# A change to a kernel

A Trainium2 kernel in Tile for eight cores. Each change is traced through the code before it is run; then its result is given, and at the end why.

## The inputs

From the reference program:

~~~python
D_MODEL = 2048
BATCH = 1
SEQ = 128
DEPTH = 1
DEC_BATCH = 1
DEC_SEQ = 512
PAST_LEN = 256
GRID_W = 64
D_MIX = D_MODEL
D_CHUNK = D_MIX // 2
D_SSM = D_MIX - D_CHUNK
CHUNK = 128
CHUNK_HEADS = 8
CHUNK_HEAD_DIM = D_CHUNK // CHUNK_HEADS
SSM_GROUP = 16
N_SSM_GROUPS = D_SSM // SSM_GROUP
SSM_STATE = 64
D_IN = 2 * D_CHUNK + D_SSM
D_FF = 4 * D_MODEL
N_MOD = 6
EPS = 1e-6
DT_MIN = 1e-3
DT_MAX = 1e-1
kernel_name = "hybrid_chunkmlp_s5_prefix_diffusion_step"
_first_inputs = setup_float32
_narrow_inputs = setup_float32
~~~

The reference program's inputs, by name, type and shape, before any split over the cores:

~~~text
x_prompt: bfloat16 [1, 128, 2048]
x_sample: bfloat16 [1, 512, 2048]
state_ssm: bfloat16 [1, 1, 2, 2, 64, 64]
c: bfloat16 [1, 2048]
c_ctx: bfloat16 [2048]
w_ada: bfloat16 [1, 2048, 12288]
b_ada: bfloat16 [1, 12288]
g_pre_mix: bfloat16 [1, 2048]
w_in: bfloat16 [1, 2048, 3072]
chunk_w_s: bfloat16 [1, 8, 128, 128]
chunk_b_s: bfloat16 [1, 8, 128]
chunk_g_v: bfloat16 [1, 1024]
ssm_lam_re: bfloat16 [1, 2, 64, 64]
ssm_lam_im: bfloat16 [1, 2, 64, 64]
ssm_log_dt: bfloat16 [1, 2, 64]
ssm_b_re: bfloat16 [1, 2, 64, 64, 16]
ssm_b_im: bfloat16 [1, 2, 64, 64, 16]
ssm_c_re: bfloat16 [1, 2, 64, 16, 64]
ssm_c_im: bfloat16 [1, 2, 64, 16, 64]
ssm_d: bfloat16 [1, 1024]
w_glu: bfloat16 [1, 1024, 1024]
b_glu: bfloat16 [1, 1024]
g_out_a: bfloat16 [1, 1024]
g_out_b: bfloat16 [1, 1024]
w_out: bfloat16 [1, 2048, 2048]
g_post_mix: bfloat16 [1, 2048]
g_pre_ffn: bfloat16 [1, 2048]
w_ff1: bfloat16 [1, 2048, 8192]
w_ff2: bfloat16 [1, 8192, 2048]
g_post_ffn: bfloat16 [1, 2048]
~~~

## The kernel

This version passes the check below. Parts that the changes do not touch are left out, as marked.

~~~python
import math
import ml_dtypes
import numpy as np
import concourse.bass as bass
from concourse import mybir
AF = mybir.ActivationFunctionType
OP = mybir.AluOpType
AX = mybir.AxisListType
BF = mybir.dt.bfloat16
F32 = mybir.dt.float32
G8 = [list(range(8))]
ALL = ("core_a", "core_b", "hbm")
EPS = 1e-6
D = 2048
TWO_PI = 2.0 * math.pi
MAGIC = 12582912.0
def input_shard_spec():
    return {
        "x_prompt": (None, ALL, None),
        "x_sample": (None, ALL, None),
        "state_ssm": (None, None, None, None, ALL, None),
        "c": (None, ALL),
# ... lines 23 to 38 left out
def _consts():
# ... lines 40 to 49 left out
    mb = np.concatenate([ms[::-1], mp[::-1]])
    row = np.concatenate([e, mf, mb])[None, :]
    cst = np.repeat(row, 128, 0).astype(np.float32)
    p = np.arange(128)
    ident = np.eye(128, dtype=np.float32)
    ssum = (p[:, None] % 16 == np.arange(16)[None, :]).astype(np.float32)
    jsum = (p[:, None] // 8 == p[None, :] // 8).astype(np.float32)
    mats = np.concatenate([ident, ssum, jsum], -1).astype(ml_dtypes.bfloat16)
    return r_emb.astype(ml_dtypes.bfloat16), c_emb.astype(ml_dtypes.bfloat16), cst, mats
MAP = {}
for _i in range(4):
    MAP["wo%d" % _i] = 16 * _i
    MAP["wf1_%d" % _i] = 80 + 8 * _i
    MAP["wf2_%d" % _i] = 8 * _i
for _i in range(6):
    MAP["wada%d" % _i] = 80 + 8 * _i
MAP.update(Cc1=41, Cc0=43.8125, dia=30.375, pr1=145, pr0=142.5, ri2g=140, h21=184.25, h20=182.75, hg1=162.25, hg0=152, cstt=31, allp2x=187, xt=0, post=4, xp=12, xsq=16, hl0=20, hl1=21.25, allp0=22.5, matst=24.5, hx=26, Bc=41,
           tB0=32, tB1=36, tC0=32, tC1=36.5, tC2=108, tC3=112.5, ang=41, angt=43.8125, qe=46.75, tb=47.25, ea=56,
           BT=48, angc=56, csn=58.8125, Cz=59.5, CT=60.5, bld=62, cld=62.5, badr=63, vrow=63.25, srow=63.5,
           wglu=64, Sb=80, Rr=82.5, tr0=85, tr1=86.25, tr2=87.5, tr3=88.75, Gt=90, H=92.5,
           win=128, allp2=187, allp3=180, rt=144, Ec=146.5, Es=147.75, uaT=149, vT=150.25,
           ggm=140, s2x=142.5, sh2x=145, ggf=147.5,
           xg0=152, xg1=162, hg=152, v2=141, vh=153.25, zt=154.5, yal=155.75, fsa=177.5, yg=160, tfr=180, wsT=142.25,
           BTT=172, CE=180, Kl=189, hT=128,
           zb=128, sig=130.5, wv=131.75, sqa=133, sqb=134.25, tmpa=135.5, yw=164, sqm=166.5,
# ... lines 75 to 79 left out
def kernel(tc, ins, outs):
    nc = tc.nc
    o_prompt, o_sample, o_state = outs
    V, A, P, T = nc.vector, nc.scalar, nc.gpsimd, nc.tensor
# ... lines 84 to 91 left out
    with es:
# ... lines 93 to 96 left out
        def ps(shape, dt=F32):
            return psp.tile(shape, dt, tag="b", name="b")
        def pt(shape, dt, name):
            if name in MAP:
                return bigp.tile(shape, dt, name=name, offset=int(MAP[name] * 1024))
            return pp.tile(shape, dt, name=name)
        def bcast(out, in_, pat):
            with tc.collective(replica_groups=G8, shared_outs=[out], sems=1) as cc:
                (r,) = cc.sems
                inc = cc.remote_dma_broadcast_einops(out, in_, remote_sem=r, repeat=pat)
                trig = cc.last_trigger
                cc.wait_inc(r, inc, acquire=[out])
            return trig.ins if hasattr(trig, "ins") else trig
        def bcast2(make, outs_, pat):
            trigs = []
            with tc.collective(replica_groups=G8, shared_outs=outs_, sems=len(outs_)) as cc:
                incs = []
                for h, (o_, r) in enumerate(zip(outs_, cc.sems)):
                    incs.append(cc.remote_dma_broadcast_einops(o_, make(h), remote_sem=r, repeat=pat))
                    trigs.append(cc.last_trigger)
                for o_, r, inc in zip(outs_, cc.sems, incs):
                    cc.wait_inc(r, inc, acquire=[o_])
            return [t_.ins if hasattr(t_, "ins") else t_ for t_ in trigs]
        def a2a2(outs_, ins_, pat):
            with tc.collective(replica_groups=G8, shared_outs=outs_, sems=len(outs_)) as cc:
                incs = [cc.remote_dma_broadcast_einops(o_, i_, remote_sem=r, rearrange=pat)
                        for o_, i_, r in zip(outs_, ins_, cc.sems)]
                for o_, r, inc in zip(outs_, cc.sems, incs):
                    cc.wait_inc(r, inc, acquire=[o_])
        def a2a(out, in_, pat):
            with tc.collective(replica_groups=G8, shared_outs=[out], sems=1) as cc:
                (r,) = cc.sems
                inc = cc.remote_dma_broadcast_einops(out, in_, remote_sem=r, rearrange=pat)
                trig = cc.last_trigger
                cc.wait_inc(r, inc, acquire=[out])
            return trig.ins if hasattr(trig, "ins") else trig
        bulk = []
        SYNC = mybir.DependencyInfo(mybir.DependencyClass.Sync, mybir.DependencyReason.DATA)
        def load(out, in_, after=(), depth=2):
            i_ = nc.sync.dma_start(out=out, in_=in_).ins
            for a_ in after:
                tc.add_manual_dep(i_, a_.name, SYNC, reason="the send goes first")
            if len(bulk) >= depth:
                tc.add_manual_dep(i_, bulk[-depth].name, SYNC, reason="few loads in flight")
            bulk.append(i_)
        ident = pt([128, 128], BF, "ident")
        ssum = pt([128, 16], BF, "ssum")
        jsum = pt([128, 128], F32, "jsum")
        ones = pt([128, 128], BF, "ones")
        epst = pt([128, 1], F32, "epst")
        xT = pt([128, 16, 80], BF, "xT")
        vecs = pt([128, 96], F32, "vecs")
        modm = pt([128, 96, 2], F32, "modm")
        ya = pt([128, 8, 80], BF, "ya")
        yb = pt([128, 8, 80], BF, "yb")
        d_x1 = nc.dram_tensor("d_x1", [80, D], BF)
        d_gg = nc.dram_tensor("d_gg", [2, D], F32)
        V.memset(ones[:], 1.0)
        V.memset(epst[:], EPS)
        if True:
            def t1(shape, dt, name):
                return pt(shape, dt, name)
            def nt(shape, name, dt=F32):
                return t1([128] + shape, dt, name)
            xt = t1([80, D], BF, "xt")
            xp = t1([80, D], BF, "xp")
            post = t1([64, D], BF, "post")
            matst = t1([128, 272], BF, "matst")
            cstt = t1([128, 9 + 160], F32, "cstt")
            csl = t1([128, 2, 2], BF, "csl")
            wada = [t1([128, 2, D], BF, "wada%d" % j) for j in range(6)]
# ... lines 168 to 174 left out
            dmy = t1([128, 1], F32, "dmy")
            def dummy(func):
                A.activation(dmy[:], epst[:], func)
            dummy(AF.Exp)
            wa = ins["w_ada"][0].rearrange("(k p) n -> p k n", p=128)
            def load_ada(j, after=()):
                for k in range(2):
                    load(wada[j][:, k], wa[:, k, j * D:(j + 1) * D], after if k == 0 else (), depth=2 if j < 2 else 3)
# ... lines 183 to 213 left out
            wi = ins["w_in"][0].rearrange("(k p) (s n) -> p k s n", p=128, s=3)
            def load_win(s, after=()):
                for kq in range(4):
                    load(win[:, 4 * kq:4 * kq + 4, s, :], wi[:, 4 * kq:4 * kq + 4, s, bass.ds(pid * 128, 128)], after if kq == 0 else (), depth=3)
# ... lines 218 to 223 left out
            BT = nt([2, 2, 8, 128], "BT", BF)
            Kl = nt([15, 128], "Kl", BF)
            CE = nt([2, 2, 9, 128], "CE", BF)
            sc = t1([128, 2, 2], BF, "sc")
            V.tensor_copy(ident[:], matst[:, 0:128])
            V.tensor_copy(ssum[:], matst[:, 128:144])
            V.tensor_copy(jsum[:], matst[:, 144:272])
            def warm(n):
                pwm = ps([128, 128])
                for _ in range(n):
                    T.matmul(pwm[:], ones[:], ones[:], start=True, stop=True)
            V.tensor_copy(srow[0:8, :].rearrange("d (g p) -> d g p", g=2), ldt[:].unsqueeze(2).to_broadcast([8, 2, 64]))
            pb = ps([128, 40], BF)
            T.transpose(pb[:], srow[:], ident[0:40, 0:40])
            prm = t1([128, 40], F32, "prm")
            V.tensor_copy(prm[:], pb[:])
# ... lines 240 to 264 left out
            def square(h):
                A.activation(xsq[:, 1024 * h:1024 * h + 1024], xp[:, 1024 * h:1024 * h + 1024], AF.Square, accum_out=xss[:, h:h + 1])
# ... lines 267 to 270 left out
            warm(40)
            def ada(j0, j1):
                n = (j1 - j0) * 16
                pm = ps([128, n, 2])
                for j in range(j1 - j0):
                    for k in range(2):
                        for q in range(16):
                            T.matmul(pm[:, 16 * j + q, :], wada[j0 + j][:, k, 128 * q:128 * q + 128], sc[:, k, :],
                                     start=(j == 0 and k == 0 and q == 0), stop=(k == 1), skip_group_check=True)
                part = t1([128, n, 2], F32, "part%d" % j0)
                V.tensor_copy(part[:], pm[:]) if j0 == 0 else A.activation(part[:], pm[:], AF.Copy)
                allp = t1([128, 8, n, 2], F32, "allp%d" % j0)
                tg_ = bcast(allp[:], part[:], "R p n c -> S p R n c")
                return allp, n, tg_
            def ada_sum(j0, j1, allp, n, tg_=None):
                tot = t1([128, n, 2], F32, "tot%d" % j0)
                V.tensor_reduce(tot[:], allp[:].rearrange("p r n c -> p n c r"), AX.X, OP.add)
                V.tensor_tensor(modm[:, j0 * 16:j1 * 16, :], tot[:], bad[:, j0 * 16:j1 * 16].unsqueeze(2).to_broadcast([128, n, 2]), OP.add)
            th = nt([8], "th")
            V.tensor_tensor(th[:], lim, dt_[:], OP.mult)
            def frac(dst, src, tmp):
                V.tensor_scalar(tmp, src, MAGIC, MAGIC, OP.add, OP.subtract)
                V.tensor_tensor(dst, src, tmp, OP.subtract)
# ... lines 294 to 308 left out
            xms = t1([80, 1], F32, "xms")
            V.tensor_tensor(xms[:], xss[:, 0:1], xss[:, 1:2], OP.add)
            V.tensor_scalar(xms[:], xms[:], 1.0 / D, EPS, OP.mult, OP.add)
            xri = t1([80, 1], F32, "xri")
            xr_ = P.tensor_tensor(xri[:], xms[:], mh[0:80, 0:1], OP.pow).ins
            for m_ in (BT, CE, Kl):
                tc.add_manual_dep(P.memset(m_[:].bitcast(F32), 0.0).ins, xr_.name, SYNC, reason="the norm goes first")
            V.tensor_tensor(ang[:], ang[:], angt[:], OP.subtract)
            ada0 = ada(0, 2)
            bad = t1([128, 96], F32, "bad")
            pb = ps([128, 96], BF)
            T.transpose(pb[:], badr[:], ident[0:96, 0:96])
            V.tensor_copy(bad[:], pb[:])
            pb = ps([128, 90], BF)
            T.transpose(pb[:], vrow[:], ident[0:90, 0:90])
            V.tensor_copy(vecs[:, 0:90], pb[:])
            def vec(nm, n):
                return vecs[:, off[nm]:off[nm] + n]
            dia = t1([80, 80], BF, "dia")
# ... lines 328 to 337 left out
            for h in (1, 0):
                for k in range(8):
                    kk = h * 8 + k
                    T.transpose(pxt[h][:, k, :], xp[:, kk * 128:(kk + 1) * 128], ident[0:80, 0:80])
            V.tensor_scalar(csn[:, 0], sh[:, :, 0:9], -2.0, 1.0, OP.mult, OP.add)
            V.tensor_scalar(Ec[:], sh[:, :, 9:89], -2.0, 1.0, OP.mult, OP.add)
            pwr = nt([2, 8, 9], "pwr")
            pre, pim = pwr[:, 0], pwr[:, 1]
            V.tensor_tensor(pwr[:], mag[:].unsqueeze(1).to_broadcast([128, 2, 8, 9]), csn[:], OP.mult)
            nn_ = nt([2, 8], "nn_")
            V.tensor_scalar(nn_[:, 0], pre[:, :, 1], -1.0, None, OP.add)
            V.tensor_copy(nn_[:, 1], pim[:, :, 1])
            qq = nt([2, 8], "qq")
            qs = nt([2, 8], "qs")
            V.tensor_tensor(qq[:], nn_[:], lrn[:].unsqueeze(1).to_broadcast([128, 2, 8]), OP.mult)
            V.tensor_tensor(qs[:], nn_[:, ::-1], lin[:], OP.mult)
            V.tensor_tensor(qq[:], qq[:], qs[:], OP.add)
            V.tensor_scalar(qs[:, 0], qq[:, 1], -1.0, None, OP.mult)
            V.tensor_copy(qs[:, 1], qq[:, 0])
            qe = nt([2, 8, 8], "qe")
            tb = nt([2, 8, 8], "tb")
            sh8 = [128, 2, 8, 8]
            V.tensor_tensor(qe[:], pre[:, :, 0:8].unsqueeze(1).to_broadcast(sh8), qq[:].unsqueeze(3).to_broadcast(sh8), OP.mult)
            V.tensor_tensor(tb[:], pim[:, :, 0:8].unsqueeze(1).to_broadcast(sh8), qs[:].unsqueeze(3).to_broadcast(sh8), OP.mult)
            V.tensor_tensor(qe[:], qe[:], tb[:], OP.add)
            qer, qei = qe[:, 0], qe[:, 1]
            for h in (1, 0):
                A.activation(xT[:, h * 8:h * 8 + 8, :], pxt[h][:], AF.Copy)
            Cz = nt([2, 2, 2, 64], "Cz", BF)
            A.activation(Cz[:], cld[:].unsqueeze(3).to_broadcast([128, 2, 2, 2, 64]), AF.Copy)
            phx = [ps([128, 8, 64]) for _ in range(2)]
            php = ps([128, 16, 16])
            for k in range(16):
                T.matmul(phx[k // 8][:, k % 8, :], xp[:, k * 128:(k + 1) * 128], dia[:, 0:64], start=True, stop=True, skip_group_check=True)
                T.matmul(php[:, k, :], xp[:, k * 128:(k + 1) * 128], dia[:, 64:80], start=True, stop=True, skip_group_check=True)
            CT = nt([2, 8, 16], "CT")
            pct = ps([128, 2, 2, 128], BF)
            for r in range(2):
                for d in range(2):
                    T.transpose(pct[:, r, d, :], Cz[:, r, d].rearrange("p g q -> p (g q)"), ident[:])
            tB = [nt([8, 8, 16], "tB%d" % i) for i in range(2)]
            Bc = nt([8, 8, 16], "Bc", BF)
            qr = qer.unsqueeze(3).to_broadcast([128, 8, 8, 16])
            qi = qei.unsqueeze(3).to_broadcast([128, 8, 8, 16])
            br = bld[:, 0].unsqueeze(2).to_broadcast([128, 8, 8, 16])
            bi = bld[:, 1].unsqueeze(2).to_broadcast([128, 8, 8, 16])
            def b_table(r):
                V.tensor_tensor(tB[0][:], qr if r == 0 else qi, br, OP.mult)
                V.tensor_tensor(tB[1][:], qi if r == 0 else qr, bi, OP.mult)
            def b_sum(r):
                V.tensor_tensor(Bc[:], tB[0][:], tB[1][:], OP.subtract if r == 0 else OP.add)
                for g in range(2):
                    pl = slice(64 * g, 64 * g + 64)
                    for d in range(2):
                        ov = BT[pl, d, r].rearrange("p e (i g h) -> p g i e h", i=4, g=2)[:, g]
                        A.activation(ov, Bc[pl, 4 * d:4 * d + 4], AF.Copy)
            BTT = nt([2, 2, 8, 128], "BTT", BF)
            def btt(r):
                for d in range(2):
                    pb = ps([128, 8, 128], BF)
                    for e in range(8):
                        T.transpose(pb[:, e, :], BT[:, d, r, e, :], ident[:])
                    A.activation(BTT[:, d, r], pb[:], AF.Copy)
            ada_sum(0, 2, *ada0)
            s1 = t1([128, 16, 2], F32, "s1")
            V.scalar_tensor_tensor(s1[:], modm[:, 16:32, :], 1.0, vec("g_pre_mix", 16).unsqueeze(2).to_broadcast([128, 16, 2]), OP.add, OP.mult)
            hx = t1([128, 16, 80], F32, "hx")
            hl = [t1([128, 8, 80], BF, "hl%d" % h) for h in range(2)]
            xg = [t1([128, 8, 8, 80], BF, "xg%d" % h) for h in range(2)]
            def own_h(h):
                k0, k1 = 8 * h, 8 * h + 8
                V.tensor_tensor(hx[:, k0:k1, 0:64], phx[h][:], s1[:, k0:k1, 0:1].to_broadcast([128, 8, 64]), OP.mult)
                V.tensor_tensor(hx[:, k0:k1, 64:80], php[:, k0:k1], s1[:, k0:k1, 1:2].to_broadcast([128, 8, 16]), OP.mult)
                V.tensor_tensor(hl[h][:, :, 0:64], hx[:, k0:k1, 0:64], modm[:, k0:k1, 0:1].to_broadcast([128, 8, 64]), OP.add)
                V.tensor_tensor(hl[h][:, :, 64:80], hx[:, k0:k1, 64:80], modm[:, k0:k1, 1:2].to_broadcast([128, 8, 16]), OP.add)
                return hl[h][:]
            xtr = bcast2(own_h, [xg[0][:], xg[1][:]], "R p k t -> S p R k t")[1]
            b_table(0)
            b_sum(0)
            warm(70)
            uaT = nt([640], "uaT", BF)
            vT = nt([640], "vT", BF)
            uT = nt([8, 80], "uT", BF)
            pws_ = {}
            def w_in(s, h):
                if h == 0:
                    pws_[s] = (ps([128, 512]), ps([128, 128]))
                pw, pw2 = pws_[s]
                for k in range(8 * h, 8 * h + 8):
                    xk = xg[h][:, :, k % 8, :]
                    T.matmul(pw[:].rearrange("p (r t) -> p r t", r=8), win[:, k, s, :], xk[:, :, 0:64], start=(k == 0), stop=(k == 15))
                    T.matmul(pw2[:].rearrange("p (r t) -> p r t", r=8), win[:, k, s, :], xk[:, :, 64:80], start=(k == 0), stop=(k == 15))
                return pw, pw2
            btt(0)
            w_in(2, 0)
            b_table(1)
            b_sum(1)
            btt(1)
            for g in range(2):
                pl = slice(64 * g, 64 * g + 64)
                for r in range(2):
                    V.tensor_copy(CT[pl, r].rearrange("p (d i) h -> p d i h", d=2),
                                  pct[pl, r].rearrange("p d (i g h) -> p g d i h", i=4, g=2)[:, g])
            tC = [nt([8, 9, 16], "tC%d" % i) for i in range(4)]
            Cc = [nt([8, 9, 16], "Cc%d" % r, BF) for r in range(2)]
            shp = [128, 8, 9, 16]
            pr = pre.unsqueeze(3).to_broadcast(shp)
            pi = pim.unsqueeze(3).to_broadcast(shp)
            cr = CT[:, 0].unsqueeze(2).to_broadcast(shp)
            ci_ = CT[:, 1].unsqueeze(2).to_broadcast(shp)
            def c_table(r):
                E_ = V if r == 0 else P
                t0_, t1_ = tC[2 * r:2 * r + 2]
                E_.tensor_tensor(t0_[:], pr, cr if r == 0 else ci_, OP.mult)
                E_.tensor_tensor(t1_[:], pi, ci_ if r == 0 else cr, OP.mult)
                if r == 0:
                    V.tensor_tensor(Cc[r][:], t0_[:], t1_[:], OP.subtract)
                else:
                    P.tensor_tensor(Cc[r][:], t0_[:], t1_[:], OP.add)
            def c_expand(r):
                for g in range(2):
                    pl = slice(64 * g, 64 * g + 64)
                    for d in range(2):
                        ov = CE[pl, d, r].rearrange("p e (i g h) -> p g i e h", i=4, g=2)[:, g]
                        if r == 0:
                            A.activation(ov, Cc[r][pl, 4 * d:4 * d + 4], AF.Copy)
                        else:
                            P.tensor_scalar(ov, Cc[r][pl, 4 * d:4 * d + 4], -1.0, None, OP.mult)
            c_table(0)
            c_table(1)
            pw, pw2 = w_in(2, 1)
            A.activation(uT[:, :, 0:64].rearrange("p t c -> p c t"), pw[:].rearrange("p (c t) -> p c t", t=8), AF.Copy)
            A.activation(uT[:, :, 64:80].rearrange("p t c -> p c t"), pw2[:].rearrange("p (c t) -> p c t", t=8), AF.Copy)
            dD = nt([128], "dD", BF)
            V.tensor_scalar(dD[:], ident[:], vec("ssm_d", 1), None, OP.mult)
            rt = nt([8, 80], "rt")
            V.tensor_copy(rt[:], mag[:, :, 8:9].to_broadcast([128, 8, 80]))
            for d, cols in ((0, (0, 64)), (1, (63, 79))):
                for cc_ in cols:
# ... lines 477 to 489 left out
            for i in range(4):
                if i < 2:
                    A.activation(Sb[:, :, :, i, :], pS[i][:], AF.Copy)
                else:
                    V.tensor_copy(Sb[:, :, :, i, :], pS[i][:])
            c_expand(0)
            c_expand(1)
            wo = ins["w_out"][0].rearrange("(k p) n -> p k n", p=128)
            wout = []
            load_win(0, [xtr])
            for k in range(4):
                load(wglu[:, 2 * k:2 * k + 2], wgl[:, 2 * k:2 * k + 2], depth=3)
            for kq in range(4):
                if kq == 2:
                    for j in range(2, 5):
                        load_ada(j)
                wout.append(pt([128, 4, D], BF, "wo%d" % kq))
                for k in range(4):
                    load(wout[kq][:, k], wo[:, 4 * kq + k, :], depth=3)
            v2 = nt([640], "v2", BF)
            def w_in_out(s_, dst, between=None):
                w_in(s_, 0)
                if between is not None:
                    between()
                pw, pw2 = w_in(s_, 1)
                A.activation(dst[:, 0:512], pw[:], AF.Copy)
                A.activation(dst[:, 512:640], pw2[:], AF.Copy)
                return pw, pw2
            def lag_kernels():
                pk = [ps([128, 8, 32]) for _ in range(2)]
                for d in range(2):
                    for i in range(4):
                        for r in range(2):
                            T.matmul(pk[d][32 * i:32 * i + 32], BT[:, d, r, 0, 32 * i:32 * i + 32], CE[:, d, r, 0:8, 32 * i:32 * i + 32],
                                     start=(r == 0), stop=(r == 1), tile_position=(0, 32 * i), skip_group_check=True)
                for i in range(4):
                    q = slice(32 * i, 32 * i + 32)
                    for r in range(2):
                        T.matmul(pk[0][q, 0], BT[:, 1, r, 0, q], CE[:, 1, r, 0, q], start=False, stop=False, tile_position=(0, 32 * i), skip_group_check=True)
                    T.matmul(pk[0][q, 0], ident[:, q], dD[:, q], start=False, stop=True, tile_position=(0, 32 * i), skip_group_check=True)
                for i in range(4):
                    q = slice(32 * i, 32 * i + 32)
                    A.activation(Kl[q, 7:15, q], pk[0][q, 0:8], AF.Copy)
                    A.activation(Kl[q, 0:7, q], pk[1][q, 7:0:-1], AF.Copy)
            pw, pw2 = w_in_out(1, vT)
            lag_kernels()
            A.activation(v2[:, 0:512], pw[:], AF.Square)
            A.activation(v2[:, 512:640], pw2[:], AF.Square)
            pvT = ps([128, 5, 128], BF)
            for c in range(5):
                T.transpose(pvT[:, c, :], vT[:, 128 * c:128 * c + 128], ident[:])
            pv = ps([128, 5])
            for c in range(5):
                T.matmul(pv[:, c:c + 1], v2[:, 128 * c:128 * c + 128], ones[:, 0:1], start=True, stop=True)
            vst = nt([5], "vst")
            A.activation(vst[:], pv[:], AF.Copy)
            vsa = nt([8, 5], "vsa")
            bcast(vsa[:], vst[:], "R p c -> S p R c")
            pws = ps([128, 128], BF)
            T.transpose(pws[:], wsl[:], ident[:])
            wsT = nt([128], "wsT", BF)
            A.activation(wsT[:], pws[:], AF.Copy)
            w_in(0, 0)
            Ecv = Ec[:].rearrange("p (d i) c -> p d i c", d=2)
            Esv = Es[:].rearrange("p (d i) c -> p d i c", d=2)
            R = nt([2, 2, 4, 80], "Rr", BF)
# ... lines 556 to 584 left out
            H = nt([2, 2, 4, 80], "H", BF)
# ... lines 586 to 600 left out
            def from_states(d):
                for hh in range(2):
                    for r in range(2):
                        for t4 in range(4):
                            t = 4 * hh + t4
                            e = t + 1 if d == 0 else 8 - t
                            for i in range(4):
                                T.matmul(py[hh][32 * i:32 * i + 32, t4, :], CE[:, d, r, e, 32 * i:32 * i + 32], H[:, r, d, i, :],
                                         start=False, stop=(d == 1 and r == 1), tile_position=(0, 32 * i), skip_group_check=True)
# ... lines 610 to 621 left out
            yg = nt([8, 80], "yg", BF)
            for hh in range(2):
                A.activation(yg[:, :, 0:64].rearrange("p s (c t) -> p t s c", t=8)[:, 4 * hh:4 * hh + 4],
                             py[hh][:, :, 0:64].rearrange("p t (s c) -> p t s c", s=8), AF.Gelu_apprx_tanh)
                A.activation(yg[:, :, 64:80].rearrange("p s (c t) -> p t s c", t=8)[:, 4 * hh:4 * hh + 4],
                             py[hh][:, :, 64:80].rearrange("p t (s c) -> p t s c", s=8), AF.Gelu_apprx_tanh)
            pw, pw2 = w_in(0, 1)
            A.activation(uaT[:, 0:512], pw[:], AF.Copy)
            A.activation(uaT[:, 512:640], pw2[:], AF.Copy)
            zt = nt([5, 128], "zt", BF)
            pz = ps([128, 4, 128])
            pz2 = ps([128, 1, 128])
            for c in range(5):
                o_ = pz[:, c, :] if c < 4 else pz2[:, 0, :]
                T.matmul(o_, vh[:, c, :], wsT[:], start=True, stop=True)
            yal = nt([8, 80], "yal", BF)
            gv = vec("chunk_g_v", 1)
            V.scalar_tensor_tensor(zt[:, 0:4], pz[:], gv, bsb[:].unsqueeze(1).to_broadcast([128, 4, 128]), OP.mult, OP.add)
            V.scalar_tensor_tensor(zt[:, 4:5], pz2[:], gv, bsb[:].unsqueeze(1), OP.mult, OP.add)
            ztf = zt[:].rearrange("p c t -> p (c t)")
            V.tensor_tensor(yal[:, :, 0:64], ztf[:, 0:512].rearrange("p (s t) -> p s t", s=8), uaT[:, 0:512].rearrange("p (s t) -> p s t", s=8), OP.mult)
            V.tensor_tensor(yal[:, :, 64:80], ztf[:, 512:640].rearrange("p (s t) -> p s t", s=8), uaT[:, 512:640].rearrange("p (s t) -> p s t", s=8), OP.mult)
            with tc.collective(replica_groups=G8, shared_outs=[yb[:], ya[:]], sems=2) as cc:
                for o_, i_, r_ in ((yb, yg, cc.sems[0]), (ya, yal, cc.sems[1])):
                    inc = cc.remote_dma_broadcast_einops(o_[:], i_[:], remote_sem=r_, rearrange="R p S f -> S p R f")
                    cc.wait_inc(r_, inc, acquire=[o_[:]])
            fs = nt([2, 2, 4], "fs", BF)
            ft = [nt([4], "ft%d" % i) for i in range(2)]
            for d, c in ((0, 79), (1, 64)):
# ... lines 651 to 657 left out
        if True:
            def t2(shape, dt, name):
                return pt([128] + shape, dt, name)
            def stat(sq, nk):
                pr_ = ps([128, 80])
                for k in range(nk):
                    T.matmul(pr_[:], ones[:], sq[:, k, :], start=(k == 0), stop=(k == nk - 1))
                return pr_
            def rinv(pr_, scale, name):
                sd = t2([80], F32, "sd")
                A.activation(sd[:], pr_[:], AF.Sqrt, scale=scale, bias=epst[:])
                ri = t2([80], F32, "ri" + name)
                V.reciprocal(ri[:], sd[:])
                return ri
# ... lines 672 to 683 left out
            for hh in range(2):
                pz = ps([128, 4, 80])
                for n in range(4):
                    nn = 4 * hh + n
                    for k in range(8):
                        T.matmul(pz[:, n, :], wglu[:, k, 128 * nn:128 * nn + 128], yb[:, k, :], start=(k == 0), stop=(k == 7))
                if hh == 0:
                    ria = rinv(stat(sqa, 8), 1.0 / 1024, "a")
                    dummy(AF.Tanh)
                    V.tensor_tensor(yw[:, 0:8], tmpa[:, 0:8], ria[:].unsqueeze(1).to_broadcast([128, 8, 80]), OP.mult)
                V.tensor_tensor(zb[:, 4 * hh:4 * hh + 4], pz[:], vec("b_glu", 8)[:, 4 * hh:4 * hh + 4].unsqueeze(2).to_broadcast([128, 4, 80]), OP.add)
                A.activation(sig[:, 4 * hh:4 * hh + 4], zb[:, 4 * hh:4 * hh + 4], AF.Tanh, scale=0.5)
            dummy(AF.Sqrt)
            nts = [(0, 6), (6, 12), (12, 16)]
            pm_ = [ps([128, b - a, 80]) for a, b in nts]
            def w_out(k0, k1):
                for k in range(k0, k1):
                    for (a, b), pq in zip(nts, pm_):
                        for n in range(a, b):
                            T.matmul(pq[:, n - a, :], wout[k // 4][:, k % 4, 128 * n:128 * n + 128], yw[:, k, :],
                                     start=(k == 0 and n == a), stop=(k == 15), skip_group_check=True)
# ... lines 705 to 747 left out
            def own_h2(h):
                hs = slice(8 * h, 8 * h + 8)
                V.tensor_tensor(h2[h][:, :, 0:64], x1[:, hs, 0:64], ts[:, hs, 0:1].to_broadcast([128, 8, 64]), OP.mult)
                V.tensor_tensor(h2[h][:, :, 64:80], x1[:, hs, 64:80], ts[:, hs, 1:2].to_broadcast([128, 8, 16]), OP.mult)
                V.tensor_copy(h2[h][:, :, 80:82], modm[:, 48 + 8 * h:56 + 8 * h, :])
                return h2[h][:]
# ... lines 754 to 778 left out
            def gate_mul():
                V.tensor_tensor(tf[:].rearrange("p c k -> p k c"), modm[:, 80:96, :], vec("g_post_ffn", 16).unsqueeze(2).to_broadcast([128, 16, 2]), OP.mult)
            def gate_f():
                ggf = pt([128, 2, 256], F32, "ggf")
                pb = ps([32, 128], BF)
                T.transpose(pb[:], tf[:].rearrange("p c k -> p (c k)"), ident[:])
                tfr = t1([32, 128], F32, "tfr")
                V.tensor_copy(tfr[:], pb[:])
                nc.sync.dma_start(out=d_gg[:, :].rearrange("c (k q) -> (c k) q", q=128), in_=tfr[:])
                for c in range(2):
                    nc.sync.dma_start(out=ggf[:, c, :], in_=d_gg[c].rearrange("(j n) -> j n", j=8).unsqueeze(0).to_broadcast([16, 8, 256]))
                return ggf
# ... lines 791 to 804 left out
            def ff1_mm(m, h):
                if h == 0:
                    pfs[m] = (ps([128, 512]), ps([128, 8, 18]))
                pf, pf2 = pfs[m]
                for k in range(8 * h, 8 * h + 8):
                    w_ = wf1[k // 4][:, k % 4, 128 * m:128 * m + 128]
                    T.matmul(pf[:].rearrange("p (r t) -> p r t", r=8), w_, hg[h][:, :, k % 8, 0:64], start=(k == 0), stop=(k == 15))
                    T.matmul(pf2[:], w_, hg[h][:, :, k % 8, 64:82], start=(k == 0), stop=(k == 15))
# ... lines 813 to 858 left out
            def reduce_mm(pq, fr, j0, j1, c0=0):
                for j in range(j0, j1):
                    T.matmul(pq[:], sall[:, 128 * j:128 * j + 128], fr[:, 256 * j - c0:256 * j - c0 + 256], start=(j == 0), stop=(j == 7))
            def reduce_el(t, pq):
                junk = pt([128, 256], BF, "junk%d" % (t % 2))
                ss = pt([128, 1], F32, "ss%d" % (t % 2))
                A.activation(junk[:], pq[:], AF.Square, accum_out=ss[:])
                fg = pt([128, 256], F32, "fg%d" % (t % 2))
                V.tensor_tensor(fg[:], pq[:], ggf[:, 0 if t < 4 else 1, :], OP.mult)
                return ss, fg
            def final(t, ss, fg):
                pj = ps([128, 1])
                T.matmul(pj[:], jsum[:], ss[:], start=True, stop=True)
                sd = pt([128, 1], F32, "sf%d" % (t % 2))
                A.activation(sd[:], pj[:], AF.Sqrt, scale=1.0 / D, bias=epst[:])
                rf = pt([128, 1], F32, "rf%d" % (t % 2))
                V.reciprocal(rf[:], sd[:])
                ob = pt([128, 256], BF, "ob%d" % (t % 2))
                V.scalar_tensor_tensor(ob[:], fg[:], rf[:], x1f[:, t, :], OP.mult, OP.add)
                return ob
            def store(t, og):
                if t < 4:
                    dst = o_sample[0].rearrange("(R t i) (j n) -> t (i j) R n", R=8, t=4, j=8)[t]
                else:
                    dst = o_prompt[0].rearrange("(R i) (j n) -> (i j) R n", R=8, j=8)
                nc.sync.dma_start(out=dst, in_=og[:])
            def new_fr(t):
                return pt([128, D], BF, "fr%d" % (t % 2))
            def new_og(t):
                return pt([128, 8, 256], BF, "og%d" % (t % 2))
# ... lines 889 to 893 left out
            for t in range(1, 4):
# ... lines 895 to 903 left out
                with tc.collective(replica_groups=G8, shared_outs=[og[:], fr[:]], sems=2) as cc:
                    sg, sa = cc.sems
                    ig = cc.remote_dma_broadcast_einops(og[:], ob[:], remote_sem=sg, repeat=GAT)
                    ia = cc.remote_dma_broadcast_einops(fr[:], state[t][:], remote_sem=sa, rearrange=A2A)
                    cc.wait_inc(sa, ia, acquire=[fr[:]])
                    cc.wait_inc(sg, ig, acquire=[og[:]])
                store(t - 1, og)
            t = 4
# ... lines 912 to 918 left out
            with tc.collective(replica_groups=G8, shared_outs=[frh[0][:], og3[:], frh[1][:], og4[:]], sems=4) as cc:
# ... lines 920 to 925 left out
                i2 = cc.remote_dma_broadcast_einops(frh[1][:], state[4][:, 1024:2048], remote_sem=s2, rearrange=A2A)
                cc.wait_inc(s0, i0, acquire=[frh[0][:]])
                pq = ps([128, 256])
                reduce_mm(pq, frh[0], 0, 4)
                warm(8)
                cc.wait_inc(s2, i2, acquire=[frh[1][:]])
                reduce_mm(pq, frh[1], 4, 8, 1024)
                ob = final(4, *reduce_el(4, pq))
                i3 = cc.remote_dma_broadcast_einops(og4[:], ob[:], remote_sem=s3, repeat=GAT)
                cc.wait_inc(s1, i1, acquire=[og3[:]])
                cc.wait_inc(s3, i3, acquire=[og4[:]])
            store(3, og3)
            store(4, og4)
~~~

## The check

Each version is built for the chip and then run in the instruction-level simulator with its race detector on. The run must end, and the outputs must be finite and agree with the reference within bounds. A version can fail by a data race, a semaphore race, a deadlock, NaN or inf, wrong values, a read of memory that it has not written, or a refusal by the build. The simulator fills memory that was never written with NaN and refuses most reads of bytes that still belong to an earlier tile. Tile gives a tile its slot at its first write; tiles of one tag take their slots in the order in which the code first writes them, while other ready work may be reordered; a deadlock over slots is found when the kernel is built.

## Change 1, to the kernel above

~~~diff
--- before.py
+++ after.py
@@ -54,7 +54,8 @@
     ident = np.eye(128, dtype=np.float32)
     ssum = (p[:, None] % 16 == np.arange(16)[None, :]).astype(np.float32)
     jsum = (p[:, None] // 8 == p[None, :] // 8).astype(np.float32)
-    mats = np.concatenate([ident, ssum, jsum], -1).astype(ml_dtypes.bfloat16)
+    gm = (p[:, None] // 16 % 2 == np.arange(2)[None, :]).astype(np.float32)
+    mats = np.concatenate([ident, ssum, jsum, gm], -1).astype(ml_dtypes.bfloat16)
     return r_emb.astype(ml_dtypes.bfloat16), c_emb.astype(ml_dtypes.bfloat16), cst, mats
 MAP = {}
 for _i in range(4):
@@ -63,7 +64,7 @@
     MAP["wf2_%d" % _i] = 8 * _i
 for _i in range(6):
     MAP["wada%d" % _i] = 80 + 8 * _i
-MAP.update(Cc1=41, Cc0=43.8125, dia=30.375, pr1=145, pr0=142.5, ri2g=140, h21=184.25, h20=182.75, hg1=162.25, hg0=152, cstt=31, allp2x=187, xt=0, post=4, xp=12, xsq=16, hl0=20, hl1=21.25, allp0=22.5, matst=24.5, hx=26, Bc=41,
+MAP.update(Cc1=41, Cc0=43.8125, dia=30.375, pr1=145, pr0=142.5, ri2g=140, h21=184.25, h20=182.75, hg1=162.25, hg0=152, cstt=31, allp2x=187, xt=0, post=4, xp=12, xsq=16, hl0=20, hl1=21.25, allp0=22.5, matst=24.5, hx=26, Bc0=41, Bc1=126,
            tB0=32, tB1=36, tC0=32, tC1=36.5, tC2=108, tC3=112.5, ang=41, angt=43.8125, qe=46.75, tb=47.25, ea=56,
            BT=48, angc=56, csn=58.8125, Cz=59.5, CT=60.5, bld=62, cld=62.5, badr=63, vrow=63.25, srow=63.5,
            wglu=64, Sb=80, Rr=82.5, tr0=85, tr1=86.25, tr2=87.5, tr3=88.75, Gt=90, H=92.5,
@@ -161,7 +162,7 @@
             xt = t1([80, D], BF, "xt")
             xp = t1([80, D], BF, "xp")
             post = t1([64, D], BF, "post")
-            matst = t1([128, 272], BF, "matst")
+            matst = t1([128, 274], BF, "matst")
             cstt = t1([128, 9 + 160], F32, "cstt")
             csl = t1([128, 2, 2], BF, "csl")
             wada = [t1([128, 2, D], BF, "wada%d" % j) for j in range(6)]
@@ -228,6 +229,8 @@
             V.tensor_copy(ident[:], matst[:, 0:128])
             V.tensor_copy(ssum[:], matst[:, 128:144])
             V.tensor_copy(jsum[:], matst[:, 144:272])
+            gmask = t1([128, 2], F32, "gmask")
+            V.tensor_copy(gmask[:], matst[:, 272:274])
             def warm(n):
                 pwm = ps([128, 128])
                 for _ in range(n):
@@ -313,8 +316,8 @@
             xr_ = P.tensor_tensor(xri[:], xms[:], mh[0:80, 0:1], OP.pow).ins
             for m_ in (BT, CE, Kl):
                 tc.add_manual_dep(P.memset(m_[:].bitcast(F32), 0.0).ins, xr_.name, SYNC, reason="the norm goes first")
+            ada0 = ada(0, 2)
             V.tensor_tensor(ang[:], ang[:], angt[:], OP.subtract)
-            ada0 = ada(0, 2)
             bad = t1([128, 96], F32, "bad")
             pb = ps([128, 96], BF)
             T.transpose(pb[:], badr[:], ident[0:96, 0:96])
@@ -344,6 +347,30 @@
             pwr = nt([2, 8, 9], "pwr")
             pre, pim = pwr[:, 0], pwr[:, 1]
             V.tensor_tensor(pwr[:], mag[:].unsqueeze(1).to_broadcast([128, 2, 8, 9]), csn[:], OP.mult)
+            phx = [ps([128, 8, 64]) for _ in range(2)]
+            php = ps([128, 16, 16])
+            for k in range(16):
+                T.matmul(phx[k // 8][:, k % 8, :], xp[:, k * 128:(k + 1) * 128], dia[:, 0:64], start=True, stop=True, skip_group_check=True)
+                T.matmul(php[:, k, :], xp[:, k * 128:(k + 1) * 128], dia[:, 64:80], start=True, stop=True, skip_group_check=True)
+            ada_sum(0, 2, *ada0)
+            s1 = t1([128, 16, 2], F32, "s1")
+            V.scalar_tensor_tensor(s1[:], modm[:, 16:32, :], 1.0, vec("g_pre_mix", 16).unsqueeze(2).to_broadcast([128, 16, 2]), OP.add, OP.mult)
+            hx = t1([128, 16, 80], F32, "hx")
+            hl = [t1([128, 8, 80], BF, "hl%d" % h) for h in range(2)]
+            xg = [t1([128, 8, 8, 80], BF, "xg%d" % h) for h in range(2)]
+            def own_h(h):
+                k0, k1 = 8 * h, 8 * h + 8
+                if h == 1:
+                    for k in range(8):
+                        for c, ph_, sl in ((0, phx[1][:, k], slice(0, 64)), (1, php[:, 8 + k], slice(64, 80))):
+                            A.activation(hl[1][:, k, sl], ph_, AF.Identity, scale=s1[:, 8 + k, c:c + 1], bias=modm[:, 8 + k, c:c + 1])
+                    return hl[1][:]
+                V.tensor_tensor(hx[:, k0:k1, 0:64], phx[h][:], s1[:, k0:k1, 0:1].to_broadcast([128, 8, 64]), OP.mult)
+                V.tensor_tensor(hx[:, k0:k1, 64:80], php[:, k0:k1], s1[:, k0:k1, 1:2].to_broadcast([128, 8, 16]), OP.mult)
+                V.tensor_tensor(hl[h][:, :, 0:64], hx[:, k0:k1, 0:64], modm[:, k0:k1, 0:1].to_broadcast([128, 8, 64]), OP.add)
+                V.tensor_tensor(hl[h][:, :, 64:80], hx[:, k0:k1, 64:80], modm[:, k0:k1, 1:2].to_broadcast([128, 8, 16]), OP.add)
+                return hl[h][:]
+            xtr = bcast2(own_h, [xg[0][:], xg[1][:]], "R p k t -> S p R k t")[1]
             nn_ = nt([2, 8], "nn_")
             V.tensor_scalar(nn_[:, 0], pre[:, :, 1], -1.0, None, OP.add)
             V.tensor_copy(nn_[:, 1], pim[:, :, 1])
@@ -361,22 +388,8 @@
             V.tensor_tensor(tb[:], pim[:, :, 0:8].unsqueeze(1).to_broadcast(sh8), qs[:].unsqueeze(3).to_broadcast(sh8), OP.mult)
             V.tensor_tensor(qe[:], qe[:], tb[:], OP.add)
             qer, qei = qe[:, 0], qe[:, 1]
-            for h in (1, 0):
-                A.activation(xT[:, h * 8:h * 8 + 8, :], pxt[h][:], AF.Copy)
-            Cz = nt([2, 2, 2, 64], "Cz", BF)
-            A.activation(Cz[:], cld[:].unsqueeze(3).to_broadcast([128, 2, 2, 2, 64]), AF.Copy)
-            phx = [ps([128, 8, 64]) for _ in range(2)]
-            php = ps([128, 16, 16])
-            for k in range(16):
-                T.matmul(phx[k // 8][:, k % 8, :], xp[:, k * 128:(k + 1) * 128], dia[:, 0:64], start=True, stop=True, skip_group_check=True)
-                T.matmul(php[:, k, :], xp[:, k * 128:(k + 1) * 128], dia[:, 64:80], start=True, stop=True, skip_group_check=True)
-            CT = nt([2, 8, 16], "CT")
-            pct = ps([128, 2, 2, 128], BF)
-            for r in range(2):
-                for d in range(2):
-                    T.transpose(pct[:, r, d, :], Cz[:, r, d].rearrange("p g q -> p (g q)"), ident[:])
             tB = [nt([8, 8, 16], "tB%d" % i) for i in range(2)]
-            Bc = nt([8, 8, 16], "Bc", BF)
+            Bc = [nt([8, 8, 16], "Bc%d" % r, BF) for r in range(2)]
             qr = qer.unsqueeze(3).to_broadcast([128, 8, 8, 16])
             qi = qei.unsqueeze(3).to_broadcast([128, 8, 8, 16])
             br = bld[:, 0].unsqueeze(2).to_broadcast([128, 8, 8, 16])
@@ -385,36 +398,34 @@
                 V.tensor_tensor(tB[0][:], qr if r == 0 else qi, br, OP.mult)
                 V.tensor_tensor(tB[1][:], qi if r == 0 else qr, bi, OP.mult)
             def b_sum(r):
-                V.tensor_tensor(Bc[:], tB[0][:], tB[1][:], OP.subtract if r == 0 else OP.add)
+                return V.tensor_tensor(Bc[r][:], tB[0][:], tB[1][:], OP.subtract if r == 0 else OP.add).ins
+            def bt_expand(r):
                 for g in range(2):
                     pl = slice(64 * g, 64 * g + 64)
                     for d in range(2):
                         ov = BT[pl, d, r].rearrange("p e (i g h) -> p g i e h", i=4, g=2)[:, g]
-                        A.activation(ov, Bc[pl, 4 * d:4 * d + 4], AF.Copy)
+                        A.activation(ov, Bc[r][pl, 4 * d:4 * d + 4], AF.Copy)
             BTT = nt([2, 2, 8, 128], "BTT", BF)
             def btt(r):
                 for d in range(2):
                     pb = ps([128, 8, 128], BF)
                     for e in range(8):
-                        T.transpose(pb[:, e, :], BT[:, d, r, e, :], ident[:])
-                    A.activation(BTT[:, d, r], pb[:], AF.Copy)
-            ada_sum(0, 2, *ada0)
-            s1 = t1([128, 16, 2], F32, "s1")
-            V.scalar_tensor_tensor(s1[:], modm[:, 16:32, :], 1.0, vec("g_pre_mix", 16).unsqueeze(2).to_broadcast([128, 16, 2]), OP.add, OP.mult)
-            hx = t1([128, 16, 80], F32, "hx")
-            hl = [t1([128, 8, 80], BF, "hl%d" % h) for h in range(2)]
-            xg = [t1([128, 8, 8, 80], BF, "xg%d" % h) for h in range(2)]
-            def own_h(h):
-                k0, k1 = 8 * h, 8 * h + 8
-                V.tensor_tensor(hx[:, k0:k1, 0:64], phx[h][:], s1[:, k0:k1, 0:1].to_broadcast([128, 8, 64]), OP.mult)
-                V.tensor_tensor(hx[:, k0:k1, 64:80], php[:, k0:k1], s1[:, k0:k1, 1:2].to_broadcast([128, 8, 16]), OP.mult)
-                V.tensor_tensor(hl[h][:, :, 0:64], hx[:, k0:k1, 0:64], modm[:, k0:k1, 0:1].to_broadcast([128, 8, 64]), OP.add)
-                V.tensor_tensor(hl[h][:, :, 64:80], hx[:, k0:k1, 64:80], modm[:, k0:k1, 1:2].to_broadcast([128, 8, 16]), OP.add)
-                return hl[h][:]
-            xtr = bcast2(own_h, [xg[0][:], xg[1][:]], "R p k t -> S p R k t")[1]
+                        T.transpose(pb[:, e, :], Bc[r][:, 4 * d:4 * d + 4, e, :].unsqueeze(2).to_broadcast([128, 4, 2, 16]), ident[:])
+                    for g in range(2):
+                        A.activation(BTT[:, d, r, :, 64 * g:64 * g + 64], pb[:, :, 64 * g:64 * g + 64], AF.Copy, scale=gmask[:, g:g + 1])
             b_table(0)
-            b_sum(0)
-            warm(70)
+            gate0 = b_sum(0)
+            warm(60)
+            for h in (1, 0):
+                A.activation(xT[:, h * 8:h * 8 + 8, :], pxt[h][:], AF.Copy)
+            Cz = nt([2, 2, 2, 64], "Cz", BF)
+            A.activation(Cz[:], cld[:].unsqueeze(3).to_broadcast([128, 2, 2, 2, 64]), AF.Copy)
+            CT = nt([2, 8, 16], "CT")
+            pct = ps([128, 2, 2, 128], BF)
+            for r in range(2):
+                for d in range(2):
+                    T.transpose(pct[:, r, d, :], Cz[:, r, d].rearrange("p g q -> p (g q)"), ident[:])
+            bt_expand(0)
             uaT = nt([640], "uaT", BF)
             vT = nt([640], "vT", BF)
             uT = nt([8, 80], "uT", BF)
@@ -428,11 +439,10 @@
                     T.matmul(pw[:].rearrange("p (r t) -> p r t", r=8), win[:, k, s, :], xk[:, :, 0:64], start=(k == 0), stop=(k == 15))
                     T.matmul(pw2[:].rearrange("p (r t) -> p r t", r=8), win[:, k, s, :], xk[:, :, 64:80], start=(k == 0), stop=(k == 15))
                 return pw, pw2
-            btt(0)
             w_in(2, 0)
             b_table(1)
             b_sum(1)
-            btt(1)
+            btt(0)
             for g in range(2):
                 pl = slice(64 * g, 64 * g + 64)
                 for r in range(2):
@@ -445,11 +455,15 @@
             pi = pim.unsqueeze(3).to_broadcast(shp)
             cr = CT[:, 0].unsqueeze(2).to_broadcast(shp)
             ci_ = CT[:, 1].unsqueeze(2).to_broadcast(shp)
+            nci = nt([8, 16], "nci")
+            V.tensor_scalar(nci[:], CT[:, 1], -1.0, None, OP.mult)
+            npm = nt([8, 9], "npm")
+            V.tensor_scalar(npm[:], pim, -1.0, None, OP.mult)
             def c_table(r):
                 E_ = V if r == 0 else P
                 t0_, t1_ = tC[2 * r:2 * r + 2]
-                E_.tensor_tensor(t0_[:], pr, cr if r == 0 else ci_, OP.mult)
-                E_.tensor_tensor(t1_[:], pi, ci_ if r == 0 else cr, OP.mult)
+                E_.tensor_tensor(t0_[:], pr, cr if r == 0 else nci[:].unsqueeze(2).to_broadcast(shp), OP.mult)
+                E_.tensor_tensor(t1_[:], pi if r == 0 else npm[:].unsqueeze(3).to_broadcast(shp), ci_ if r == 0 else cr, OP.mult)
                 if r == 0:
                     V.tensor_tensor(Cc[r][:], t0_[:], t1_[:], OP.subtract)
                 else:
@@ -462,12 +476,14 @@
                         if r == 0:
                             A.activation(ov, Cc[r][pl, 4 * d:4 * d + 4], AF.Copy)
                         else:
-                            P.tensor_scalar(ov, Cc[r][pl, 4 * d:4 * d + 4], -1.0, None, OP.mult)
+                            P.tensor_copy(ov, Cc[r][pl, 4 * d:4 * d + 4])
             c_table(0)
             c_table(1)
             pw, pw2 = w_in(2, 1)
+            btt(1)
             A.activation(uT[:, :, 0:64].rearrange("p t c -> p c t"), pw[:].rearrange("p (c t) -> p c t", t=8), AF.Copy)
             A.activation(uT[:, :, 64:80].rearrange("p t c -> p c t"), pw2[:].rearrange("p (c t) -> p c t", t=8), AF.Copy)
+            bt_expand(1)
             dD = nt([128], "dD", BF)
             V.tensor_scalar(dD[:], ident[:], vec("ssm_d", 1), None, OP.mult)
             rt = nt([8, 80], "rt")
@@ -496,16 +512,14 @@
             c_expand(1)
             wo = ins["w_out"][0].rearrange("(k p) n -> p k n", p=128)
             wout = []
-            load_win(0, [xtr])
+            load_win(0, [gate0])
             for k in range(4):
                 load(wglu[:, 2 * k:2 * k + 2], wgl[:, 2 * k:2 * k + 2], depth=3)
             for kq in range(4):
-                if kq == 2:
-                    for j in range(2, 5):
-                        load_ada(j)
                 wout.append(pt([128, 4, D], BF, "wo%d" % kq))
                 for k in range(4):
-                    load(wout[kq][:, k], wo[:, 4 * kq + k, :], depth=3)
+                    if kq < 2:
+                        load(wout[kq][:, k], wo[:, 4 * kq + k, :], depth=3)
             v2 = nt([640], "v2", BF)
             def w_in_out(s_, dst, between=None):
                 w_in(s_, 0)
@@ -532,12 +546,9 @@
                     A.activation(Kl[q, 7:15, q], pk[0][q, 0:8], AF.Copy)
                     A.activation(Kl[q, 0:7, q], pk[1][q, 7:0:-1], AF.Copy)
             pw, pw2 = w_in_out(1, vT)
-            lag_kernels()
             A.activation(v2[:, 0:512], pw[:], AF.Square)
             A.activation(v2[:, 512:640], pw2[:], AF.Square)
-            pvT = ps([128, 5, 128], BF)
-            for c in range(5):
-                T.transpose(pvT[:, c, :], vT[:, 128 * c:128 * c + 128], ident[:])
+            w_in(0, 0)
             pv = ps([128, 5])
             for c in range(5):
                 T.matmul(pv[:, c:c + 1], v2[:, 128 * c:128 * c + 128], ones[:, 0:1], start=True, stop=True)
@@ -545,11 +556,17 @@
             A.activation(vst[:], pv[:], AF.Copy)
             vsa = nt([8, 5], "vsa")
             bcast(vsa[:], vst[:], "R p c -> S p R c")
+            lag_kernels()
+            pw, pw2 = w_in(0, 1)
+            A.activation(uaT[:, 0:512], pw[:], AF.Copy)
+            A.activation(uaT[:, 512:640], pw2[:], AF.Copy)
+            pvT = ps([128, 5, 128], BF)
+            for c in range(5):
+                T.transpose(pvT[:, c, :], vT[:, 128 * c:128 * c + 128], ident[:])
             pws = ps([128, 128], BF)
             T.transpose(pws[:], wsl[:], ident[:])
             wsT = nt([128], "wsT", BF)
             A.activation(wsT[:], pws[:], AF.Copy)
-            w_in(0, 0)
             Ecv = Ec[:].rearrange("p (d i) c -> p d i c", d=2)
             Esv = Es[:].rearrange("p (d i) c -> p d i c", d=2)
             R = nt([2, 2, 4, 80], "Rr", BF)
@@ -625,9 +642,6 @@
                              py[hh][:, :, 0:64].rearrange("p t (s c) -> p t s c", s=8), AF.Gelu_apprx_tanh)
                 A.activation(yg[:, :, 64:80].rearrange("p s (c t) -> p t s c", t=8)[:, 4 * hh:4 * hh + 4],
                              py[hh][:, :, 64:80].rearrange("p t (s c) -> p t s c", s=8), AF.Gelu_apprx_tanh)
-            pw, pw2 = w_in(0, 1)
-            A.activation(uaT[:, 0:512], pw[:], AF.Copy)
-            A.activation(uaT[:, 512:640], pw2[:], AF.Copy)
             zt = nt([5, 128], "zt", BF)
             pz = ps([128, 4, 128])
             pz2 = ps([128, 1, 128])
@@ -641,10 +655,13 @@
             ztf = zt[:].rearrange("p c t -> p (c t)")
             V.tensor_tensor(yal[:, :, 0:64], ztf[:, 0:512].rearrange("p (s t) -> p s t", s=8), uaT[:, 0:512].rearrange("p (s t) -> p s t", s=8), OP.mult)
             V.tensor_tensor(yal[:, :, 64:80], ztf[:, 512:640].rearrange("p (s t) -> p s t", s=8), uaT[:, 512:640].rearrange("p (s t) -> p s t", s=8), OP.mult)
-            with tc.collective(replica_groups=G8, shared_outs=[yb[:], ya[:]], sems=2) as cc:
-                for o_, i_, r_ in ((yb, yg, cc.sems[0]), (ya, yal, cc.sems[1])):
-                    inc = cc.remote_dma_broadcast_einops(o_[:], i_[:], remote_sem=r_, rearrange="R p S f -> S p R f")
-                    cc.wait_inc(r_, inc, acquire=[o_[:]])
+            gate1 = V.tensor_copy(dmy[:], zt[:, 0, 0:1]).ins
+            for kq in (2, 3):
+                for k in range(4):
+                    load(wout[kq][:, k], wo[:, 4 * kq + k, :], [gate1] if kq == 2 and k == 0 else (), depth=3)
+            for j in range(2, 5):
+                load_ada(j)
+            a2a2([yb[:], ya[:]], [yg[:], yal[:]], "R p S f -> S p R f")
             fs = nt([2, 2, 4], "fs", BF)
             ft = [nt([4], "ft%d" % i) for i in range(2)]
             for d, c in ((0, 79), (1, 64)):
@@ -687,13 +704,11 @@
                     nn = 4 * hh + n
                     for k in range(8):
                         T.matmul(pz[:, n, :], wglu[:, k, 128 * nn:128 * nn + 128], yb[:, k, :], start=(k == 0), stop=(k == 7))
-                if hh == 0:
-                    ria = rinv(stat(sqa, 8), 1.0 / 1024, "a")
-                    dummy(AF.Tanh)
-                    V.tensor_tensor(yw[:, 0:8], tmpa[:, 0:8], ria[:].unsqueeze(1).to_broadcast([128, 8, 80]), OP.mult)
                 V.tensor_tensor(zb[:, 4 * hh:4 * hh + 4], pz[:], vec("b_glu", 8)[:, 4 * hh:4 * hh + 4].unsqueeze(2).to_broadcast([128, 4, 80]), OP.add)
                 A.activation(sig[:, 4 * hh:4 * hh + 4], zb[:, 4 * hh:4 * hh + 4], AF.Tanh, scale=0.5)
             dummy(AF.Sqrt)
+            ria = rinv(stat(sqa, 8), 1.0 / 1024, "a")
+            V.tensor_tensor(yw[:, 0:8], tmpa[:, 0:8], ria[:].unsqueeze(1).to_broadcast([128, 8, 80]), OP.mult)
             nts = [(0, 6), (6, 12), (12, 16)]
             pm_ = [ps([128, b - a, 80]) for a, b in nts]
             def w_out(k0, k1):
~~~

### Trace

1. The hunks, in the diff's order.
   - `_consts`: adds `gm`, so `mats` is 274 wide.
   - `MAP`: `Bc=41` becomes `Bc0=41, Bc1=126`.
   - `matst` is `[128, 274]`; `gmask` `[128, 2]` F32 is added.
   - `ada0` moves ahead of the `ang` subtraction.
   - `phx`, `php`, `ada_sum`, `s1`, `own_h` and `bcast2` move up. Half 1 of `own_h` goes to ScalarE.
   - `xT`, `Cz`, `CT` and `pct` move down; `Bc` is split in two; `bt_expand` is new; `btt` transposes `Bc[r]` and masks.
   - `btt(0)`, `btt(1)`, `bt_expand(1)` are placed anew; `warm(70)` becomes `warm(60)`.
   - `nci` and `npm` carry the minus sign; `P.tensor_copy` replaces the negation.
   - `load_win(0)` waits for `gate0`; `wo2`, `wo3` and `wada2..4` load after `gate1`.
   - `lag_kernels`, `w_in(0, *)` and `pvT` are reordered; one `a2a2` replaces the open collective.
   - `ria` moves after both GLU halves.

2. Mask width and bytes. `mats` is 128+16+128+2 = 274 columns, and `matst[:, 272:274]` reads the last two. The tile takes 548 bytes from 24.5 KiB and ends near 25.04 KiB, below `hx` at 26. The load of `matst` and part of `MAP` are left out. Among printed names nothing lies there.

3. Does the new `btt` give the old `BTT`? Before, `BT[q, (i g h)]` held `Bc[q, 4d+i, e, h]` where g = q//64, and zero elsewhere. Now `Bc[r][:, 4 * d:4 * d + 4, e, :]` is `[128,4,16]`, and the broadcast makes `[128,4,2,16]`, which is 128 columns with column 32i+16g+h. After the transpose, partition 32i+16g+h holds `Bc[q, 4d+i, e, h]` in column q. For g=0, columns 0..63 are scaled by `gmask[:, 0]`, which is 1 where `p // 16 % 2` is 0. Partition 0 keeps columns 0..63; partition 16 zeroes them and keeps 64..127; partition 127 (127//16 = 7, odd) keeps 64..127. That equals the old pattern. The last trip, d=1, e=7, reads `Bc[r][:, 4:8, 7, :]`, in range. Both halves are written, so no part of `BTT` is unwritten.

4. Is the transpose operand legal? Its dim 0 is the partition; later dims step 128, 0 and 1 elements within the row, which keeps the Trainium skill's SBUF rule that partitions come from dim 0 alone. Output and input are BF; `pb` is 8*128*2 = 2048 bytes, one bank, and every output run is even and aligned. The other printed transposes pass a two-dimensional view, so acceptance of a four-dimensional one rests on the builder, which no printed line settles. The element count is 128 on both sides.

5. Who writes `Bc0` and `Bc1`? `b_sum(0)` writes `Bc[0]` before `bt_expand(0)` and `btt(0)`; `b_sum(1)` writes `Bc[1]` before `btt(1)` and `bt_expand(1)`. Each takes 8*8*16*2 = 2048 bytes: 41..43 and 126..128. `Cc1` at 41 is first written by `c_table(1)`, after both readers of `Bc0` in code. `win` starts at 128, so it is clear. `wada5` is 120..128 and does overlap `Bc1`; its load and use are left out. The printed list `range(2, 5)` omits 5 and now comes after every use of `Bc1`. `tC3` ends at 117. Open only in lines not printed.

6. Is `BT` still right for `lag_kernels`? It reads e=0 of both r. `bt_expand(0)` and `bt_expand(1)` both come before it, and the Pool memset of `BT` comes before both. `wo3` (48..64) covers `BT` at 48..56, but is now written behind `gate1`, after `lag_kernels` in code. This closes.

7. Moved `own_h`. The new block needs `bad`, `vecs`, `dia`, `xp` and `ada0`; all are written above it. `hx` is 16*80*4 = 5120 bytes, 26..31, over `dia` at 30.375, whose last printed readers, the `phx`/`php` matmuls, come first. For h=1, k=0 ScalarE uses `s1[:, 8, c:c+1]`, `modm[:, 8, c:c+1]`; k=7 uses index 15. The old code used slices 8:16 for both, so `s1*x + modm` is the same function without an fp32 intermediate tile. All columns 0..79 of `hl[1]` are written. `scale` and `bias` are `[128,1]` F32, the pointer form the Trainium skill's ScalarE page allows.

8. Could VectorE reading `php[:, 0:8]` collide with ScalarE reading `php[:, 8:16]`? Both are in one bank, and reads against reads collide by the Trainium skill's PSUM page. The accesses are on one pool tile, and Tile orders any same-bank pair of two engines within a tensor. This closes.

9. PSUM slots. During the moved block the live tiles are two `pxt`, two `phx` (2048 bytes each), `php`, then `pwm`: six. After that, `pct`, the two `pws_[2]` tiles and the two `pb` of a `btt` make five. Later the pair of `w_in(1)` dies at the `v2` squares, the pair of `w_in(0)` lives across `pv` and two `pk`: five. The old order kept the `w_in(0)` pair live through the left-out state code, so the new peak there is lower. The number of slots is not printed; none of these sets exceeds eight banks.

10. Does delaying `xT` close a loop? `pxt` is read by ScalarE copies that depend only on transposes. `warm(60)` needs one slot and no data. Nothing the broadcast waits for needs `xT`. No cycle.

11. Signs in the C table. The old value was -(pr*ci + pi*cr). The new one is pr*(-ci) + (-pi)*cr, the same. `nci` `[8,16]` broadcasts over 9 and `npm` `[8,9]` over 16. VectorE writes both before `c_table(1)`; Pool reads SBUF only. `CT` is written by VectorE just above. This closes.

12. Gates. `gate0` is `b_sum(0)`, which waits on no later load. `gate1` reads `zt`, which needs `wsT`, `vh` and the `w_in` results; `load_win(0)` is ahead of the gated loads, and `wo2`, `wo3` are used only in `w_out`. Could `wada2` be read before its load? The printed lines between show no `ada(2, ...)`; a few are left out.

13. Early `uaT`. It occupies 149..150.25, next to `vT` at 150.25. `rt` ends at 146.5, and `wsT` (142.25), `vh` (153.25) and `zt` (154.5) miss it. `vh`, `zt`, `yal` and `yg` lie over `xg0` (152..162), whose last reader `w_in(0, 0)` is earlier. `w_in(0, 1)` reads `xg1` at 162..172, also earlier than before.

14. `a2a2` issues both sends and then waits on each with its own semaphore; removing the interleaved wait leaves both waits present. Reader order is kept by `acquire`.

15. `ria` is needed by `yw[:, 0:8]`, still written before `w_out` is defined. `sqa` (133) and `tmpa` (135.5) are clear of `zb` (128..130.5) and `sig` (130.5..131.75). `dummy(AF.Tanh)` only warmed a table.

16. Space. `gmask`, `nci` and `npm` add about 808 bytes if unmapped; the total cannot be formed, growth is small.

17. Forecast. No printed line gives a certain fault. The riskiest new accesses are the broadcast transpose operand, closed in arithmetic by step 3, and `Bc1` at 126 under `wada5`, closed for printed loads by step 5. A build refusal is the leading alternative.

Verdict before the run: it passes the check (chance of passing: 70 in 100).

### Result

The version was refused by the build.

~~~text
AssertionError: matmul: the stationary operand (lhsT) lowers to [[1024, 128], [128, 4], [0, 2], [1, 16]], which must be a [K, M] pattern with exactly one free dimension (got 4 dims including the partition dim); slice or rearrange lhsT so its free dims merge (the compiler back end: "RHS AP can only have one free dimension")
~~~

## Why change 1 failed

Another version passed the same check. Against the failing version (the hunks that bear on the fault; one other is left out):

~~~diff
--- before.py
+++ after.py
@@ -386,31 +386,32 @@
             sh8 = [128, 2, 8, 8]
             V.tensor_tensor(qe[:], pre[:, :, 0:8].unsqueeze(1).to_broadcast(sh8), qq[:].unsqueeze(3).to_broadcast(sh8), OP.mult)
             V.tensor_tensor(tb[:], pim[:, :, 0:8].unsqueeze(1).to_broadcast(sh8), qs[:].unsqueeze(3).to_broadcast(sh8), OP.mult)
-            V.tensor_tensor(qe[:], qe[:], tb[:], OP.add)
-            qer, qei = qe[:, 0], qe[:, 1]
-            tB = [nt([8, 8, 16], "tB%d" % i) for i in range(2)]
-            Bc = [nt([8, 8, 16], "Bc%d" % r, BF) for r in range(2)]
-            qr = qer.unsqueeze(3).to_broadcast([128, 8, 8, 16])
-            qi = qei.unsqueeze(3).to_broadcast([128, 8, 8, 16])
-            br = bld[:, 0].unsqueeze(2).to_broadcast([128, 8, 8, 16])
-            bi = bld[:, 1].unsqueeze(2).to_broadcast([128, 8, 8, 16])
+            qp = nt([2, 2, 8, 4], "qp")
+            for d in range(2):
+                V.tensor_tensor(qp[:, :, d].rearrange("p r e i -> p r i e"), qe[:, :, 4 * d:4 * d + 4], tb[:, :, 4 * d:4 * d + 4], OP.add)
+            tB = [nt([2, 32, 16], "tB%d" % i) for i in range(2)]
+            Bc = [nt([64, 2, 16], "Bc%d" % r, BF) for r in range(2)]
             def b_table(r):
-                V.tensor_tensor(tB[0][:], qr if r == 0 else qi, br, OP.mult)
-                V.tensor_tensor(tB[1][:], qi if r == 0 else qr, bi, OP.mult)
+                for x in range(2):
+                    for d in range(2):
+                        V.tensor_tensor(tB[x][:, d].rearrange("p (e i) h -> p e i h", e=8),
+                                        qp[:, r if x == 0 else 1 - r, d].unsqueeze(3).to_broadcast([128, 8, 4, 16]),
+                                        bld[:, x, 4 * d:4 * d + 4].unsqueeze(1).to_broadcast([128, 8, 4, 16]), OP.mult)
             def b_sum(r):
-                return V.tensor_tensor(Bc[r][:], tB[0][:], tB[1][:], OP.subtract if r == 0 else OP.add).ins
+                V.tensor_tensor(Bc[r][:, :, 0], tB[0][:].rearrange("p d q h -> p (d q) h"), tB[1][:].rearrange("p d q h -> p (d q) h"),
+                                OP.subtract if r == 0 else OP.add)
+                return V.tensor_copy(Bc[r][:, :, 1], Bc[r][:, :, 0]).ins
             def bt_expand(r):
                 for g in range(2):
                     pl = slice(64 * g, 64 * g + 64)
-                    for d in range(2):
-                        ov = BT[pl, d, r].rearrange("p e (i g h) -> p g i e h", i=4, g=2)[:, g]
-                        A.activation(ov, Bc[r][pl, 4 * d:4 * d + 4], AF.Copy)
+                    ov = BT[pl, :, r].rearrange("p d e (i g h) -> p g d (e i) h", i=4, g=2)[:, g]
+                    A.activation(ov, Bc[r][pl, :, 0].rearrange("p (d q) h -> p d q h", d=2), AF.Copy)
             BTT = nt([2, 2, 8, 128], "BTT", BF)
             def btt(r):
                 for d in range(2):
                     pb = ps([128, 8, 128], BF)
                     for e in range(8):
-                        T.transpose(pb[:, e, :], Bc[r][:, 4 * d:4 * d + 4, e, :].unsqueeze(2).to_broadcast([128, 4, 2, 16]), ident[:])
+                        T.transpose(pb[:, e, :], Bc[r][:, 32 * d + 4 * e:32 * d + 4 * e + 4].rearrange("p i g h -> p (i g h)"), ident[:])
                     for g in range(2):
                         A.activation(BTT[:, d, r, :, 64 * g:64 * g + 64], pb[:, :, 64 * g:64 * g + 64], AF.Copy, scale=gmask[:, g:g + 1])
             b_table(0)
~~~

The message names the stationary operand of a matmul, and its numbers fit one operand: `Bc[r][:, 4 * d:4 * d + 4, e, :].unsqueeze(2).to_broadcast([128, 4, 2, 16])`, passed to `T.transpose` in `btt`. `Bc[r]` is `[8, 8, 16]`, so its row is 8*8*16 = 1024 elements. The slice steps 8*16 = 128 elements over 4 values of i, the broadcast steps 0 over 2, and h steps 1 over 16. That gives `[[1024, 128], [128, 4], [0, 2], [1, 16]]`.

The deciding rule comes from the message: lhsT must be a `[K, M]` pattern with exactly one free dimension. The data operand of this transpose lowers to lhsT. The three free dimensions cannot merge, because 16 elements at step 1 meet a step of 0, and 2 at step 0 meet a step of 128. The count of 128 columns is correct but does not help.

The repair makes `Bc` `[64, 2, 16]`, writes the second copy with `V.tensor_copy(Bc[r][:, :, 1], Bc[r][:, :, 0])`, and orders rows as 32d+4e+i. Four consecutive rows are then 4*2*16 = 128 contiguous elements, which `rearrange("p i g h -> p (i g h)")` merges into one free dimension. `qp`, `b_table` and `bt_expand` follow that order. This cures the fault: the duplicate is now stored instead of described by a zero step.

On a chip. The build refuses this version, so no program exists and nothing reaches a chip.

The trace in hindsight. Step 4 reached the right operand and failed to close it. It wrote that acceptance of "a four-dimensional one rests on the builder, which no printed line settles", then let the matching element count stand. Step 17 called the operand "closed in arithmetic by step 3", but step 3 proves only which value lands in which column, not that the instruction can encode the pattern. Step 2 also wrote that among printed names nothing lies at 24.5 to 25.04 KiB. That is false: `MAP` puts `wo1` at 16, its `[128, 4, D]` BF tile is 16 KiB and covers 16..32, and `wf2_3` starts at 24. The slip has no part in this refusal, since the load of `wo1` stands in the code after the copies that read `matst`.

What step 4 assumed unchecked was that a stationary operand may have as many free dimensions as other operands. The page rule it cited, partitions from dim 0 alone, says nothing of that. The printed code gave a warning: the `pct` transposes flatten `Cz` with `"p g q -> p (g q)"`, the one of `tf` uses `"p c k -> p (c k)"`, and every printed weight slice, such as `win[:, k, s, :]`, has one free dimension, while moving operands such as `xk[:, :, 0:64]` have two. The strides 128, 0, 1, written out, show that no merge exists.

To carry over. When a change feeds a new view to `T.transpose` as data, or to `T.matmul` as lhsT, write out its step and count pairs and check that the free dimensions merge into one; a zero-step broadcast between two real dimensions does not.
